# A change to a kernel

A Trainium2 kernel in raw Bass. Each change is traced through the code before it is run; then its result is given, and at the end why.

## The inputs

From the reference program:

~~~python
D_MODEL = 1024
BATCH = 1
SEQ = 512
DEPTH = 2
N_META = 16
EPS = 1e-6
A_HEADS = 4
A_WIDTH = D_MODEL
A_HEAD_DIM = A_WIDTH // A_HEADS
A_CHUNK = 64
B_WIDTH = D_MODEL
B_BLOCKS = 8
B_BLOCK_DIM = B_WIDTH // B_BLOCKS
B_CONV = 4
LRU_C = 8.0
C_HEADS = D_MODEL // 128
C_QK_DIM = D_MODEL // (2 * C_HEADS)
C_V_DIM = 2 * C_QK_DIM
ROT_DIM = C_QK_DIM // 4
ROPE_THETA = 500000.0
Q_BLOCK = 128
D_FF = 4 * D_MODEL
N_AB = (DEPTH + 1) // 2
N_C = DEPTH // 2
AB_SPLITS = [A_WIDTH, A_WIDTH, A_WIDTH, A_WIDTH, A_HEADS, A_HEADS, B_WIDTH, B_WIDTH]
AB_IN = sum(AB_SPLITS)
C_SPLITS = [C_HEADS * 2 * C_QK_DIM, C_HEADS * 2 * C_QK_DIM, C_HEADS * C_V_DIM]
C_IN = sum(C_SPLITS)
HEAD_DIM = 64
N_EVEN = (DEPTH + 1) // 2
N_ODD = DEPTH // 2
NORM_EPS = 1e-6
D_FF_2 = ((8 * D_MODEL // 3 + 255) // 256) * 256
POOL_WINDOWS = (2, 4, 8, 16)
POOL_GROUPS = len(POOL_WINDOWS)
POOL_WIDTH = D_MODEL // 4
POOL_GC = POOL_WIDTH // POOL_GROUPS
ATTN_Q_HEADS = (3 * D_MODEL // 4) // HEAD_DIM
def setup_inputs(seed=0):
    out = dict(first_inputs(seed))
    for name, value in second_inputs(seed + 1).items():
        if name != "x":
            out[name + "_2"] = value
    return out
def setup_inputs(seed=0):
    import zlib
    import numpy as np
    out = dict(_drawn_inputs(seed))
    spreads = {}
    factors = {'lru_b_r': 64.0,
     'lru_b_i': 52.262,
     'ev_sink_2': 8.0,
     'cv_dw_b_2': 6.577,
     'cv_ln_g_2': 4.577,
     'cv_ln_b_2': 26.56,
     'ssm_conv_b_2': 3.775,
     'ssm_D_2': 10.31,
     'ssm_norm_w_2': 5.222}
    for name, (base, spread) in spreads.items():
        noise = np.random.default_rng([zlib.crc32(name.encode()), seed]).standard_normal(out[name].shape)
        drawn = base * np.exp(spread * noise) if base else spread * noise
        out[name] = jnp.asarray(drawn.astype(out[name].dtype))
    for name, factor in factors.items():
        out[name] = (out[name] * factor).astype(out[name].dtype)
    return out
~~~

## The kernel

This version passes the check below. Parts that the changes do not touch are left out, as marked.

~~~python
import math
from contextlib import ExitStack
import numpy as np
import concourse.bass as bass
from concourse import mybir
P = 128
D = 1024
DT = D // P
META = 16
SEQ = 512
T1 = META + SEQ
T2 = SEQ
# ... lines 13 to 27 left out
SSM_HEADS, SSM_GROUPS = 16, 4
EPS = 1e-6
BIG = 1e30
CHUNKS = {}
# ... lines 32 to 35 left out
        CHUNKS[name] = n
# ... lines 37 to 62 left out
N_CHUNKS = CHUNKS["end"]
# ... lines 64 to 75 left out
NORMS = {}
# ... lines 77 to 79 left out
    for name, size in order:
        NORMS[name] = (q, base, size)
# ... lines 82 to 84 left out
def build(nc, xT, weights, vecs, mats, lru_w, pool_w, rope1, rope2, pool_inv, out):
    f32, f32r = mybir.dt.float32, mybir.dt.float32r
    ALU, ACT, AX = mybir.AluOpType, mybir.ActivationFunctionType, mybir.AxisListType
    tt, stt, ts = nc.vector.tensor_tensor, nc.vector.scalar_tensor_tensor, nc.vector.tensor_scalar
    mm = nc.tensor.matmul
    ctx = ExitStack()
    with ctx:
# ... lines 92 to 97 left out
        XH, XL = sb("x_hi", [P, DT, T1], f32r), sb("x_lo", [P, DT, T1], f32r)
        y_at = nc.sbuf_base
        YH, YL = sb("y_hi", [P, DT, T1], f32r), sb("y_lo", [P, DT, T1], f32r)
        XA = nc.alloc_sbuf_tensor_at("x_space", [P, 2 * DT * T1], f32, offset=x_at)
        YA = nc.alloc_sbuf_tensor_at("y_space", [P, 2 * DT * T1], f32, offset=y_at)
        RAW = sb("w_raw", [P, 4, DT * P])
# ... lines 104 to 109 left out
        ones = sb("ones", [P, P])
# ... lines 111 to 126 left out
        def area(at, tiles, width=T1):
            return AR[:, at * T1:at * T1 + tiles * width].rearrange("p (f t) -> p f t", t=width)
        G = ctx.enter_context(nc.psum_tensor("psum", [P, 8, 512], f32))
        GF = G[:, :, :].rearrange("p b n -> p (b n)")
        SCR = area(29, 6)
# ... lines 132 to 136 left out
        def vec(name, i=0, rows=P):
            return V[0:rows, VEC[name] + i:VEC[name] + i + 1]
# ... lines 139 to 142 left out
        high_ready, low_ready, low_by_dve = sem("high_ready"), sem("low_ready"), sem("low_by_dve")
# ... lines 144 to 151 left out
        sq_in, sum_in, var_in, std_in = sem("sq_in"), sem("sum_in"), sem("var_in"), sem("std_in")
        h_ready, h_high, h_low = sem("h_ready"), sem("h_high"), sem("h_low")
# ... lines 154 to 156 left out
        st = {k: sem(k) for k in (
            "lru_w", "lru_sp", "lru_xc", "lru_ps", "lru_sg", "lru_ex", "lru_v", "lru_sq", "lru_h", "lru_ge",
            "ml_gate", "ml_abs", "ml_m", "ml_em", "ml_tr", "ml_col", "ml_vt", "ml_vc", "ml_bc", "ml_bcc",
            "ml_s", "ml_dg", "ml_d", "ml_p", "ml_pv", "ml_h", "ml_sig", "ml_rc", "ml_og",
            "c_lam", "c_lex", "c_mask", "c_rot", "c_rope", "c_vt", "c_vc", "c_s", "c_mx", "c_e", "c_pd", "c_pt",
            "c_ptc", "c_pv", "c_o",
# ... lines 163 to 197 left out
            for c in range(count - 4 * full):
                step(full, c)
        def pieces(c0, c1):
            return [(a, b) for a, b in ((c0, min(c1, 512)), (max(c0, 512), c1)) if a < b]
# ... lines 202 to 208 stand in the diff
            if name == "oddp":
                slots5 = ([(RES_A[:, 2 * i, :], RES_A[:, 2 * i + 1, :]) for i in range(2)] +
                          [(RES_B[:, 2 * i, :], RES_B[:, 2 * i + 1, :]) for i in range(3)])
            for i in range(5):
                RESIDENT[n + 2 + i], FREE_AT[n + 2 + i] = slots5[i], n + (name in ("evenp", "oddp"))
            FREE_AT[n + 7] = n + 2
            if name in AFTER:
# ... lines 216 to 221 stand in the diff
            return WH[:, (n + c) % 2, :], WL[:, (n + c) % 2, :]
        def load_chunk(sp, n, slot):
            sp.dma_start(RAW[:, slot, :], weights[n]).then_inc(raw_loaded[slot], 16)
        BY_DVE = CHUNKS["xbc"] + 2, CHUNKS["o_out_g"] + 2
        def low_wait(eng, n, i=0, c=0):
            at = n + c + 1
            if BY_DVE[0] <= n + c < BY_DVE[1]:
                eng.wait_ge(low_by_dve, 4 * i + at - BY_DVE[0])
            elif n + c >= BY_DVE[1]:
                eng.wait_ge(low_ready, 4 * i + at - (BY_DVE[1] - BY_DVE[0]))
            else:
                eng.wait_ge(low_ready, 4 * i + at)
        def stream(sp):
# ... lines 235 to 248 left out
            loads(BY_DVE[1] + 4, N_CHUNKS)
        def split_high(act, n, i, c):
            act.wait_ge(raw_loaded[(n + c) % 4], 16 * (i + (n + c) // 4 + 1))
            at = n + 4 * i + c if isinstance(i, int) else None
            if at in FREE_AT:
# ... lines 254 to 268 stand in the diff
                        one(n, 0, 0)
                    at = b
            fours(pool, end - at, lambda i, c: one(at, i, c))
        def product(pe, n, count, hi, lo, kt=8, start=0, follow=False, parts=None):
            w = width(n)
            if start >= count:
                return
            if not start and not follow and parts is None:
                pe.wait_ge(psum_free, n + 4)
            def step(i, c, waits=False):
                low_wait(pe, n, i, c)
                pe.wait_ge(psum_free, 4 * i + n + c - slots(n) + 1 + 4)
                o = acc(n, c)
                banks = o.shape[1]
                wh, wl = weight_parts(n, i, c)
                last = None
                for k in range(kt):
                    if waits:
                        pe.wait_ge(h_low, parts + k + 1)
                    for p, (wt, x) in enumerate(((wh, hi), (wh, lo), (wl, hi))):
                        for a in range(banks):
                            last = mm(o[:, a, :], wt[:, k * P:k * P + P],
                                      x[:, k, a * (w // banks):(a + 1) * (w // banks)],
                                      start=(k == 0 and p == 0), stop=(k == kt - 1 and p == 2))
                last.then_inc(tile_done, 1)
            if parts is not None:
                step(0, 0, True)
                start = 1
            fours(pe, count, step, start=start)
        def act_idle(act, n, count, start=0):
            def step(i, c):
                if n + c + 2 + 4 * (i if isinstance(i, int) else 0) < N_CHUNKS:
                    split_high(act, n + 2, i, c)
            fours(act, count, step, peel=(n + count + 2 > N_CHUNKS), start=start)
# ... lines 303 to 308 left out
        def take_copy(dve, n, count, dst):
            w = width(n)
            take(dve, n, count, lambda ps, i, c: nc.vector.tensor_copy(toks(dst[:, 4 * i + c, 0:w], n), ps))
# ... lines 312 to 318 left out
        def take_scaled_add(dve, n, count, dst, w):
            def step(i, c):
                t = SCR[:, 4 + c % 2, 0:w]
                dve.drain()
                dve.wait_ge(tile_done, 4 * i + n + c + 1)
                tt(toks(t, n), acc(n, c), toks(RS[:, 0:w], n), ALU.mult).then_inc(psum_free, 1)
# ... lines 325 to 383 stand in the diff
        order += [(f"mlp1_{p}", f) for p, f in enumerate(FF1_PARTS)]
        def ffn_order(i):
            return [(f"ffn{i}_{p}", f) for p, f in enumerate(FF2_PARTS)]
        order += ffn_order(0) + [("e_pool", 2), ("e_attn", 6)] + ffn_order(1) + ffn_order(2)
        order += [("o_g", 4), ("ssm", 8)] + ffn_order(3)
        at = ready = 0
        for name, size in order:
            SPLIT_AT[name] = (at, size)
            READY_AT[name] = ready
            at += size
            if not (name.startswith(("mlp0_", "mlp1_", "ffn")) or name in ("e_attn", "o_g")):
                ready += size
        def split_end(name):
            return sum(SPLIT_AT[name])
# ... lines 398 to 403 left out
        CLOSES = list(CLOSING)
# ... lines 405 to 411 left out
        def gains(name, i):
            return [vec(name, 8 * i + f) for f in range(DT)]
# ... lines 414 to 416 left out
        def square(act, name, f, src, w):
            dst = ACC if f == 0 else SQ[f % 2]
            nc.scalar.activation(dst[:, 0:w], src, ACT.Square).then_inc(squared, 1)
# ... lines 420 to 426 left out
        def high_part(act, name, f, w):
            r = resid(not wide(name))[f]
            nc.scalar.activation(parts_of(name)[0][:, f, 0:w], r, ACT.Copy, scale=prep_gain(name, f)).then_inc(x_high, 1)
        def low_part(dve, name, f, w):
# ... lines 431 to 433 left out
            stt(lo[:, f, 0:w], r, prep_gain(name, f), hi[:, f, 0:w], ALU.mult, ALU.subtract).then_inc(x_low, 1)
# ... lines 435 to 449 left out
        def root_act(act, name, w):
            act.wait_ge(mean_ready, SUMS.index(name) + 1)
            n = len(token_tiles(w))
            nc.scalar.activation(SCOL[:, 0:n], VCOL[:, 0:n], ACT.Sqrt).then_inc(dev_ready, 1)
        def root_dve(dve, name, w, scale=1.0):
# ... lines 455 to 459 left out
            nc.vector.reciprocal(RCOL[:, 0:n], SCOL[:, 0:n]).then_inc(root_ready, 1)
        def scale_act(act, name, w, func):
            act.wait_ge(spread, SUMS.index(name) + 1)
            nc.scalar.activation(RS[:, 0:w], GF[:, 3072:3072 + w], func).then_inc(scale_ready, 1)
# ... lines 464 to 485 left out
        def half_passes(n, c, k, kt, hi, lo, h):
            wh, wl = weight_parts(n, 0, c)
# ... lines 488 to 536 left out
        def first_act(act, name, n, func=ACT.Copy):
# ... lines 538 to 541 left out
            else:
                act.wait_ge(wide_mean, WIDE_SUMS.index(name) + 1)
                nc.scalar.activation(DEV, VAR, ACT.Sqrt).then_inc(wide_dev, 1)
                split_high(act, n + 5, 0, 0)
        def first_dve(dve, name, n):
# ... lines 547 to 549 left out
            else:
                k = WIDE_SUMS.index(name)
                dve.wait_ge(wide_summed, 16 * (k + 1))
                ts(VAR, G[:, 4, :], 1.0 / D, EPS, ALU.mult, ALU.add).then_inc(wide_mean, 1)
# ... lines 554 to 588 left out
        def close_pe(pe, name, hi, lo, parts):
            stage, kt = CLOSING[name]
# ... lines 591 to 609 left out
        def close_act(act, name, src):
# ... lines 611 to 613 left out
            def tile_square(m):
# ... lines 615 to 619 left out
                nc.scalar.activation(dst[:, c], src[f][:, c], ACT.Square).then_inc(squared, 1)
            def root(h):
                act.wait_ge(mean_ready, sum_at(name, h) + 1)
                nc.scalar.activation(SCOL[:, 2 * h:2 * h + 2], VCOL[:, 2 * h:2 * h + 2], ACT.Sqrt).then_inc(dev_ready, 1)
            def part(m):
# ... lines 625 to 628 left out
                nc.scalar.activation(XH[:, f, c], r[f][:, c], ACT.Copy, scale=prep_gain(nxt, f)).then_inc(x_high, 1)
                if m > 3:
                    act.wait_ge(wide_summed, 16 * WIDE_SUMS.index(nxt) + m - 3)
                nc.scalar.activation(PREP_SQ[m % 4], r[f][:, c], ACT.Square).then_inc(prep_squared, 1)
# ... lines 633 to 659 left out
        def close_dve(dve, name, finish, y, g, scale):
# ... lines 661 to 680 left out
            def root(h):
                dve.wait_ge(dev_ready, sum_at(name, h) + 1)
                nc.vector.reciprocal(RCOL[:, 2 * h:2 * h + 2], SCOL[:, 2 * h:2 * h + 2]).then_inc(root_ready, 1)
            def update(m):
# ... lines 685 to 689 left out
                if y is None:
                    stt(r[f][:, c], r[f][:, c], g[f], ps, ALU.mult, ALU.mult).then_inc(updated, 1)
# ... lines 692 to 697 left out
            def low(m):
# ... lines 699 to 702 left out
                stt(XL[:, f, c], r[f][:, c], prep_gain(nxt, f), XH[:, f, c], ALU.mult, ALU.subtract).then_inc(x_low, 1)
# ... lines 704 to 731 left out
        def heads_pe(pe, heads, size, base, bc, w, beside=None):
# ... lines 733 to 736 left out
            for h in range(heads):
                pe.wait_ge(hn_sq, base + size * (h + 1))
# ... lines 739 to 745 left out
            pe.wait_ge(hn_rec, 1 if base == 0 else 2)
# ... lines 747 to 759 left out
        def heads_act(act, name, src, heads, size, base, bc, hi, w, beside=None):
            cols = len(token_tiles(w)) * heads
            for i in range(heads * size):
                if i >= 4:
                    act.wait_ge(hn_sum, bc + (i - 4) // size + 1)
                nc.scalar.activation(HSQ[i % 4][:, 0:w], src[:, i, 0:w], ACT.Square).then_inc(hn_sq, 1)
            if beside:
                beside(1)
            act.wait_ge(hn_var, 1 if base == 0 else 2)
            nc.scalar.activation(HDEV[:, 0:cols], HVAR[:, 0:cols], ACT.Sqrt).then_inc(hn_dev, 1)
# ... lines 770 to 777 left out
        def heads_dve(dve, name, src, heads, size, dims, g, base, bc, hi, lo, w, beside=None, floor=None):
# ... lines 779 to 782 left out
            if floor is None:
                ts(HVAR[:, 0:cols], G[:, 4, 0:cols], 1.0 / dims, EPS, ALU.mult, ALU.add).then_inc(hn_var, 1)
            else:
                stt(HVAR[:, 0:cols], G[:, 4, 0:cols], 1.0 / dims, floor, ALU.mult, ALU.add).then_inc(hn_var, 1)
            dve.wait_ge(hn_dev, 1 if base == 0 else 2)
            nc.vector.reciprocal(HCOL[:, 0:cols], HDEV[:, 0:cols]).then_inc(hn_rec, 1)
# ... lines 789 to 791 left out
            def make(i):
                h = i // size
                if i % size == 0:
                    dve.wait_ge(hn_bc, bc + h + 1)
                last = stt(SCR[:, 2 + i % 2, 0:w], src[:, i, 0:w], g[i], GF[:, HB[h % 2]:HB[h % 2] + w],
                           ALU.mult, ALU.mult).then_inc(h_ready, 1)
            make(0)
            for i in range(n):
# ... lines 800 to 803 left out
                dve.wait_ge(h_high, SPLIT_AT[name][0] + i + 1)
                last = tt(lo[:, i, 0:w], SCR[:, 2 + i % 2, 0:w], hi[:, i, 0:w], ALU.subtract).then_inc(h_low, 1)
# ... lines 806 to 822 left out
        def mlp_act(act, l):
            w = width(CHUNKS[f"mlp{l}_up0"])
            first_act(act, f"mlp{l}", CHUNKS[f"mlp{l}_up0"], ACT.Square)
            for p, f in enumerate(FF1_PARTS):
                n = CHUNKS[f"mlp{l}_up{p}"]
                def hidden(i, c):
                    act.wait_ge(psum_free, 4 * i + n + c + 1 + 4)
                    nc.scalar.activation(YH[:, 4 * i + c, 0:w], SCR[:, 2 + c % 2, 0:w], ACT.Square).then_inc(h_high, 1)
# ... lines 831 to 842 left out
        def mlp_dve(dve, l):
# ... lines 844 to 846 left out
            for p, f in enumerate(FF1_PARTS):
                n, s = CHUNKS[f"mlp{l}_up{p}"], SPLIT_AT[f"mlp{l}_{p}"][0]
                def step(i, c):
                    dve.wait_ge(tile_done, 4 * i + n + c + 1)
                    ps = acc(n, c)
                    ts(toks(SCR[:, 2 + c % 2, 0:w], n), ps, 0.0, None, ALU.max).then_inc(psum_free, 1)
# ... lines 853 to 855 left out
                    dve.wait_ge(h_high, 4 * i + s + c + 1)
                    tt(YL[:, 4 * i + c, 0:w], SCR[:, c % 2, 0:w], YH[:, 4 * i + c, 0:w], ALU.subtract).then_inc(h_low, 1)
# ... lines 858 to 889 left out
        def ffn_act(act, i):
            first_act(act, f"f{i}", CHUNKS[f"ffn{i}_up0"])
            for p, f in enumerate(FF2_PARTS):
                n = CHUNKS[f"ffn{i}_up{p}"]
                def work(j, c):
# ... lines 895 to 898 left out
                    else:
                        nc.scalar.activation(YH[:, 2 * j + c // 2, 0:T2], SCR[:, c // 2, 0:T2],
                                             ACT.Copy).then_inc(h_high, 1)
# ... lines 902 to 911 left out
        def ffn_dve(dve, i):
            first_dve(dve, f"f{i}", CHUNKS[f"ffn{i}_up0"])
            for p, f in enumerate(FF2_PARTS):
                n, (s, _) = CHUNKS[f"ffn{i}_up{p}"], SPLIT_AT[f"ffn{i}_{p}"]
                u = i * sum(FF2_PARTS) + sum(FF2_PARTS[:p])
                def step(j, c):
# ... lines 918 to 920 left out
                    if c % 2 == 0:
                        tt(SCR[:, 2 + c // 2, 0:T2], acc(n, c)[:, 0, :], RS[:, 0:T2], ALU.mult).then_inc(psum_free, 1)
# ... lines 923 to 926 left out
                    dve.wait_ge(h_high, 2 * j + s + c // 2 + 1)
                    tt(YL[:, 2 * j + c // 2, 0:T2], SCR[:, c // 2, 0:T2], YH[:, 2 * j + c // 2, 0:T2],
                       ALU.subtract).then_inc(h_low, 1)
# ... lines 930 to 966 left out
        def lru_act(act):
# ... lines 968 to 977 left out
            for f in range(DT):
# ... lines 979 to 984 left out
                nc.scalar.activation(IG, GF[:, 3072:3072 + T1], ACT.Sigmoid,
                                     bias=vec("b_i", f)).then_inc(st["lru_sg"], 1)
# ... lines 987 to 991 left out
                nc.scalar.activation(VV, UU, ACT.Sqrt, scale=-1.0).then_inc(st["lru_sq"], 1)
                act.wait_ge(h_ready, READY_AT["lru"] + f + 1)
                nc.scalar.activation(XH[:, f, :], SCR[:, 2 + f % 2, :], ACT.Copy).then_inc(h_high, 1)
# ... lines 995 to 1010 left out
        def lru_dve(dve):
# ... lines 1012 to 1020 left out
            ts(DECAY, SM[:, 8:16], -LRU_C, None, ALU.mult).then_inc(st["lru_sp"], 1)
# ... lines 1022 to 1030 left out
            for f in range(DT):
# ... lines 1032 to 1034 left out
                stt(UU, UU, 1.0, TH, ALU.add, ALU.mult).then_inc(st["lru_v"], 1)
# ... lines 1036 to 1047 left out
                tt(SCR[:, 2 + f % 2, :], UU, GATE[:, f, :], ALU.mult).then_inc(h_ready, 1)
                dve.drain()
                dve.wait_ge(h_high, SPLIT_AT["lru"][0] + f + 1)
                tt(XL[:, f, :], SCR[:, 2 + f % 2, :], XH[:, f, :], ALU.subtract).then_inc(h_low, 1)
# ... lines 1052 to 1060 left out
        QA, KA, VF = area(0, 8), area(8, 8), area(26, 8)
# ... lines 1062 to 1074 left out
        def vt_act(act, done, copied, vt, rest):
            for f in range(DT):
# ... lines 1077 to 1080 left out
                nc.scalar.activation(rest[0:META, P * f:P * f + P], GF[0:META, bank + 512:bank + 640],
                                     ACT.Copy).then_inc(copied, 1)
# ... lines 1083 to 1142 left out
        def mlstm_act(act):
# ... lines 1144 to 1153 left out
            for h in range(A_HEADS):
# ... lines 1155 to 1158 left out
                nc.scalar.activation(EMB, GF[:, 1024:1024 + T1], ACT.Copy).then_inc(st["ml_bcc"], 1)
# ... lines 1160 to 1168 left out
                nc.scalar.activation(RC, GF[:, 1024:1024 + T1], ACT.Abs).then_inc(st["ml_sig"], 1)
# ... lines 1170 to 1178 left out
        def mlstm_dve(dve):
            for s, row, bias in (("gi", GI, "i_bias"), ("gf", GX, "f_bias")):
# ... lines 1181 to 1183 left out
                ts(row, row, vec(bias, 0, A_HEADS), None, ALU.add).then_inc(psum_free, 1)
# ... lines 1185 to 1200 left out
            ts(RL, RL, -1.0, 88.0, ALU.mult, ALU.min).then_inc(st["ml_m"], 1)
# ... lines 1202 to 1204 left out
            nc.vector.tensor_copy(ACOL[0:META, 16:20], GF[0:META, 2064:2068]).then_inc(st["ml_col"], 1)
# ... lines 1206 to 1244 left out
        T_BANK, O_BANK = 6, 7
# ... lines 1246 to 1263 left out
        def rot_pe(pe, f):
            src = (QA, KA)[f // DT]
# ... lines 1266 to 1272 left out
        def rope_dve(dve, f):
            src = (QA, KA)[f // DT][:, f % DT, :]
# ... lines 1275 to 1279 left out
            tt(src, ROT_W[0], ROT_W[1], ALU.add).then_inc(st["c_rope"], 1)
# ... lines 1281 to 1287 left out
        def values_act(act, f):
# ... lines 1289 to 1291 left out
            nc.scalar.activation(VT_META[0:META, P * f:P * f + P], G[0:META, O_BANK, 0:P],
                                 ACT.Copy).then_inc(st["c_vc"], 1)
        def diff_pe(pe):
# ... lines 1295 to 1309 left out
            def scores(n):
# ... lines 1311 to 1320 left out
                for c in range(2):
                    bank, k0, _ = score_parts(n, c)[-1]
# ... lines 1323 to 1356 left out
        def diff_act(act):
# ... lines 1358 to 1378 left out
            for n, (h, i) in enumerate(C_UNITS):
# ... lines 1380 to 1386 left out
                src = G[0:META, T_BANK, 384:512] if i < 3 else G[0:META, O_BANK, 0:P]
                nc.scalar.activation(PT_META[:, P * i:P * i + P], src, ACT.Copy).then_inc(st["c_ptc"], 1)
# ... lines 1389 to 1481 left out
        def even_pe(pe):
# ... lines 1483 to 1534 left out
            def values(u):
                p, n = E_UNITS[u]
                b0, b1 = band(n)
                copied(pe, u)
                if n == 0:
                    if p >= 2:
                        pe.wait_ge(h_low, SPLIT_AT["e_attn"][0] + p - 1)
                    else:
                        pe.wait_ge(h_ready, READY_AT["e_pool"] + 1 + p)
                for c in range(2):
                    kv = (2 * p + c) // GROUP
                    for b in range(b0, b1 + 1):
                        last = mm(G[:, 6 + p % 2, P * n + HD * c:P * n + HD * c + HD],
                                  EPT[u % 2][:, c, P * (b - b0):P * (b - b0) + P], EVT[:, b, HD * kv:HD * kv + HD],
                                  start=(b == b0), stop=(b == b1))
                if n == NB - 1:
                    last.then_inc(st["e_pv"], 1)
# ... lines 1552 to 1588 left out
        def even_act(act):
# ... lines 1590 to 1592 left out
            for f in range(2):
                act_idle(act, CHUNKS["ev"] + f, 1)
                for i in range(2):
                    act.wait_ge(st["e_dup"], 2 * f + i + 1)
                    nc.scalar.activation(KD[:, 2 * f + i, 0:T2], G[:, 4 + i, :], ACT.Copy).then_inc(st["e_kd"], 1)
            for f in range(6):
                act_idle(act, CHUNKS["eq"] + f, 1)
                if f < 2:
                    act.wait_ge(st["e_vt"], f + 1)
                    nc.scalar.activation(EVT[:, :, P * f:P * f + P],
                                         G[:, 6 + f, :].rearrange("p (j m) -> p j m", m=P), ACT.Copy).then_inc(st["e_vc"], 1)
            def exponents(u):
# ... lines 1605 to 1609 left out
                for c in range(2):
                    at = 2 * u + c
# ... lines 1612 to 1619 left out
            def pair_high(p):
                act.wait_ge(st["e_ot"], p + 1)
                nc.scalar.activation(YH[:, 2 + p, 0:T2], G[:, 6 + p % 2, :], ACT.Copy).then_inc(h_high, 1)
            split_act(act, "e_pool", [YH[:, f, 0:T2] for f in range(2)], T2)
            exponents(0)
            for u, (p, n) in enumerate(E_UNITS):
# ... lines 1626 to 1628 left out
                if n in (0, 3):
                    act.wait_ge(st["e_pt"], u + 1)
                    nc.scalar.activation(EPT[u % 2][:, :, 0:w], G[:, 4:6, 0:w], ACT.Copy).then_inc(st["e_ptc"], 1)
# ... lines 1632 to 1635 left out
        def even_dve(dve):
# ... lines 1637 to 1705 left out
            def pair_low(p):
                dve.wait_ge(h_high, SPLIT_AT["e_attn"][0] + p + 1)
                tt(YL[:, 2 + p, 0:T2], G[:, 6 + p % 2, :], YH[:, 2 + p, 0:T2], ALU.subtract).then_inc(h_low, 1)
            dve.wait_ge(st["e_pm"], 1)
            for f in range(2):
                ts(SCR[:, 2 + f, 0:T2], G[:, 6 + f, :], vec("pool_scale", f), None, ALU.mult).then_inc(h_ready, 1)
# ... lines 1712 to 1714 left out
            for f in range(2):
                dve.wait_ge(h_high, SPLIT_AT["e_pool"][0] + f + 1)
                tt(YL[:, f, 0:T2], SCR[:, 2 + f, 0:T2], YH[:, f, 0:T2], ALU.subtract).then_inc(h_low, 1)
# ... lines 1718 to 1731 left out
            close_dve(dve, "evenp", lambda ps, f, c: nc.vector.tensor_copy(YF[:, f, c], ps), YF, gains("norm_w_2", 3), 1.0)
        XBC = area(0, 16)
        XST = AR[:, 16 * T1:16 * T1 + 4 * D].rearrange("p (j m) -> p j m", m=D)
        DTR = AR[0:32, 24 * T1:24 * T1 + T2]
        def columns(at, *shape):
            n = math.prod(shape)
            flat = AR[:, 25 * T1 + at:25 * T1 + at + n]
# ... lines 1739 to 1741 left out
        NDH = 2 * SSM_HEADS
        DTC, DTE, DTZ, DTW = (columns(128 * i, 4, NDH) for i in range(4))
        LDT, SE, COLB = (columns(512 + 128 * i, 4, NDH) for i in range(3))
        CS, OF, RK = columns(896, 3, 4, SSM_HEADS), columns(1088, 3, 2, SSM_HEADS), columns(1184, 3, NDH)
# ... lines 1746 to 1749 left out
        STG, CV = area(31, 2), area(33, 2)
        GP = YA[:, 0:4 * (T2 + CONV_K - 1)].rearrange("p (f t) -> p f t", t=T2 + CONV_K - 1)
        SZ = [YA[:, DT * T1 * i + 2176 + T2 * f:DT * T1 * i + 2176 + T2 * f + T2] for i in range(2) for f in range(4)]
        CO = [YA[:, (DT + f) * T1:(DT + f) * T1 + T2] for f in range(4)]
# ... lines 1754 to 1759 stand in the diff
        CBS = XA[:, 3 * D:5 * D].rearrange("p (j t) -> p j t", j=4)
        CBD = [XA[:, 5 * D + T2 * i:5 * D + T2 * (i + 1)].rearrange("p (j m) -> p j m", j=4) for i in range(2)]
        OM = [XA[:, 6 * D + T2 * i:6 * D + T2 * (i + 1)].rearrange("p (j m) -> p j m", j=4) for i in range(2)]
        GSQ = XA[:, 7 * D:7 * D + T2]
        YOFF = [ROPE[:, 0, 0:T2], ROPE[:, 1, 0:T2], ACC[:, 0:T2]]
        HG = SSM_HEADS // SSM_GROUPS
# ... lines 1766 to 1773 left out
        def odd_pe(pe):
            first_halves(pe, "odd", CHUNKS["ga"])
            product(pe, CHUNKS["ga"], 4, XH, XL, start=3)
            product(pe, CHUNKS["gb"], 4, XH, XL, follow=True)
            product(pe, CHUNKS["dt"], 1, XH, XL, follow=True)
            for c in range(16):
                product(pe, CHUNKS["xbc"] + c, 1, XH, XL, follow=True)
# ... lines 1781 to 1841 left out
            def decays(h):
# ... lines 1843 to 1846 left out
                for a, m in enumerate((mask_gb, mask_b)):
                    bank = 2 * (h % 2) + a
                    mm(G[:, bank, :], SELB[0:96, SSM_HEADS * a + h:SSM_HEADS * a + h + 1].broadcast_to([96, P]), SRB[0:96, :],
# ... lines 1850 to 1853 left out
            def from_states(f):
                g, c0 = f // 2, P * (f % 2)
                pe.wait_ge(st["o_oe"], 3 * (g + 1))
                if f >= 2:
                    pe.wait_ge(st["o_yd"], f - 1)
                for j in range(NB):
# ... lines 1860 to 1865 stand in the diff
            pe.wait_ge(st["o_gc"], 1)
            for f in range(4):
                last = mm(G[:, 6, :], ones[:, :], CO[f], start=(f == 0), stop=(f == 3))
            last.then_inc(st["o_mu"], 1)
            carried(0)
            for f in range(4):
                pe.wait_ge(sq_in, f + 1)
                mm(G[:, 7, :], ones[:, :], GSQ, start=(f == 0), stop=(f == 3)).then_inc(sum_in, 1)
            for h in range(SSM_HEADS):
                g = h // HG
                if h % HG == 1 and g + 1 < SSM_GROUPS:
                    scores(g + 1)
                if h % HG == 3 and g + 1 < SSM_GROUPS:
                    carried(g + 1)
                if h == 2:
# ... lines 1881 to 1886 stand in the diff
                              XST[:, j, HP * h:HP * h + HP], OM[h % 2][:, j, :], start=False, stop=(j == NB - 1))
# ... lines 1888 to 1896 stand in the diff
            def step(i, c):
                split_high(act, CHUNKS["gb"] + 2, i, c)
                act.wait_ge(psum_free, 4 * i + CHUNKS["gb"] + c + 1 + 4)
                nc.scalar.activation(SB_[:, 4 * i + c, 0:T2], SB_[:, 4 * i + c, 0:T2],
                                     ACT.Sigmoid).then_inc(st["o_sl"], 1)
            fours(act, 4, step)
            act_idle(act, CHUNKS["dt"], 1)
            act.wait_ge(st["o_gp"], 1)
            def activated(c):
                act.wait_ge(st["o_cv"], c + 1)
                nc.scalar.activation(XBC[:, c, 0:T2], CV[:, c % 2, 0:T2], ACT.Silu).then_inc(st["o_si"], 1)
            for c in range(16):
                split_high(act, CHUNKS["xbc"] + 2, 0, c)
# ... lines 1910 to 1925 left out
                nc.scalar.activation(CV[:, c % 2, 0:T2], STG[:, c % 2, 0:T2], ACT.Identity, bias=vec("sconv_b", c),
                                     scale=vec("sconv_w", c)).then_inc(st["o_ft"], 1)
# ... lines 1928 to 1930 left out
            def x_copy(f):
                act.wait_ge(st["o_xt"], f + 1)
                nc.scalar.activation(XST[:, :, P * f:P * f + P],
                                     G[:, 5 + f % 2, :].rearrange("p (j m) -> p j m", m=P), ACT.Copy).then_inc(st["o_xc"], 1)
# ... lines 1935 to 1941 left out
            def score_copies(g):
                if g:
                    act.wait_ge(st["o_of"], 3 * g)
                for j in range(NB):
# ... lines 1946 to 1951 left out
                    nc.scalar.activation(CBD[g % 2][:, j, :], G[:, b, P * j:P * j + P], ACT.Copy).then_inc(st["o_cc"], 1)
            def decays(h):
# ... lines 1954 to 1957 left out
                for a in range(2):
                    for j in range(NB):
                        last = nc.scalar.activation(w[:, a, j, :], G[:, 2 * (h % 2) + a, P * j:P * j + P], ACT.Exp,
                                                    bias=COLB[:, j, SSM_HEADS * a + h:SSM_HEADS * a + h + 1])
# ... lines 1962 to 1967 left out
            for f in range(4):
                if f:
                    act.wait_ge(sum_in, f)
                nc.scalar.activation(GSQ, CO[f], ACT.Square).then_inc(sq_in, 1)
            act.wait_ge(var_in, 1)
            nc.scalar.activation(SCR[:, 5, 0:T2], SCR[:, 4, 0:T2], ACT.Sqrt).then_inc(std_in, 1)
            for h in range(2, SSM_HEADS):
# ... lines 1975 to 1977 left out
                if h == 7:
                    act.wait_ge(st["o_g"], 1)
                    for f in range(4):
                        nc.scalar.activation(CO[f], CO[f], ACT.Silu, bias=vec("ln_b", f))
                    act.drain()
# ... lines 1983 to 1993 stand in the diff
            take_scaled(dve, CHUNKS["ga"], 4, GA)
            take_scaled(dve, CHUNKS["gb"], 4, SB_)
            dve.wait_ge(tile_done, CHUNKS["dt"] + 1)
            tt(DTR, acc(CHUNKS["dt"], 0)[0:32, 0, :], RS[0:32, 0:T2], ALU.mult).then_inc(psum_free, 1)
# ... lines 1998 to 2005 left out
            for f in range(4):
                last = ts(CO[f], GP[:, f, 0:T2], vec("dw_w", f), vec("dw_b", f), ALU.mult, ALU.add)
# ... lines 2008 to 2010 left out
            ts(TRI, mask_ge, 1.0, 0.0, ALU.add, ALU.max)
# ... lines 2012 to 2071 left out
            def low_weights(n):
                dve.wait_ge(high_ready, n + 1)
                tt(WL[:, n % 2, :], RAW[:, n % 4, :], WH[:, n % 2, :], ALU.subtract).then_inc(low_by_dve, 1)
# ... lines 2075 to 2115 left out
            def finish(f):
# ... lines 2117 to 2120 left out
                tt(XBC[:, f, 0:T2], XBC[:, f, 0:T2], SZ[f], ALU.mult).then_inc(st["o_z"], 1)
# ... lines 2122 to 2131 left out
            dve.wait_ge(sum_in, 4)
            ts(SCR[:, 4, 0:T2], G[:, 7, :], 1.0 / 512, EPS, ALU.mult, ALU.add).then_inc(var_in, 1)
            for h in range(SSM_HEADS):
# ... lines 2135 to 2142 left out
                if h == 0:
                    dve.wait_ge(std_in, 1)
                    nc.vector.reciprocal(SCR[:, 4, 0:T2], SCR[:, 5, 0:T2])
                if h == 1:
                    dve.drain()
                    for f in range(4):
                        last = stt(CO[f], CO[f], vec("ln_g", f), SCR[:, 4, 0:T2], ALU.mult, ALU.mult)
                    last.then_inc(st["o_g"], 1)
                if h == 10:
                    for f in range(4):
                        dve.wait_ge(h_high, SPLIT_AT["o_g"][0] + f + 1)
                        tt(YL[:, f, 0:T2], CO[f], YH[:, f, 0:T2], ALU.subtract).then_inc(h_low, 1)
                if h % HG == 1 and g + 1 < SSM_GROUPS:
                    scaled_rows(g + 1)
                if h % HG == 3 and g + 1 < SSM_GROUPS:
                    dve.wait_ge(st["o_y"], h)
                    from_carried(g + 1)
                if h % 2 == 0 and h:
                    finish(h // 2 - 1)
# ... lines 2162 to 2173 stand in the diff
        @block.sync
        def _(sp):
            sp.dma_start(V[:, :], vecs).then_inc(vecs_loaded, 16)
            for f in range(DT):
                sp.dma_start(H[:, f, :], xT[P * f:P * f + P, :]).then_inc(x_loaded[f], 16)
                if f < 4:
                    load_chunk(sp, f, f)
            for dst, src in ((ident[:, :], mats[:, 0, :]), (LRU_W, lru_w), (MATS[:, :, :], mats[:, 1:9, :]),
                             (PW[:, :, :], pool_w), (ROPE[:, :, :], rope1)):
                sp.dma_start(dst, src).then_inc(const_loaded, 16)
# ... lines 2184 to 2190 left out
        def _(pool):
            pool_stream(pool, 0, BY_DVE[0])
            pool_stream(pool, BY_DVE[1], N_CHUNKS)
        @block.scalar
        def _(act):
            act.wait_ge(vecs_loaded, 16)
            for f in range(DT):
# ... lines 2198 to 2202 left out
                if f < 2:
                    split_high(act, 0, 0, f)
# ... lines 2205 to 2217 left out
        def _(dve):
            nc.vector.memset(ones[:, :], 1.0).then_inc(ones_ready, 1)
# ... lines 2220 to 2241 left out
        def _(pe):
# ... lines 2243 to 2265 left out
def pack_weights(x):
# ... lines 2267 to 2278 left out
    for l in range(2):
        at = 0
# ... lines 2281 to 2288 left out
    for i in range(4):
        g, u, d = (x[f"ffn_w_{s}_2"][i // 2, i % 2] for s in ("gate", "up", "down"))
        at = 0
# ... lines 2292 to 2333 left out
    for base in (0, 64):
# ... lines 2335 to 2337 left out
    for base in (0, 64):
# ... lines 2339 to 2342 left out
        for base in (0, 64):
# ... lines 2344 to 2357 left out
        for base in (0, 64):
# ... lines 2359 to 2390 left out
~~~

## The check

Each version is built for the chip and then run in the instruction-level simulator with its race detector on. The run must end, and the outputs must be finite and agree with the reference within bounds. A version can fail by a data race, a semaphore race, a deadlock, NaN or inf, wrong values, a read of memory that it has not written, or a refusal by the build. The simulator fills memory that was never written with NaN and refuses most reads of bytes that still belong to an earlier tile.

## Change 1, to the kernel above

~~~diff
--- before.py
+++ after.py
@@ -202,7 +202,7 @@
         AFTER = {"final": "f0", "f0p": "even", "evenp": "f1", "f1p": "f2", "f2p": "odd", "oddp": "f3"}
         CLOSING = {"final": ("mlp1_down3", 8), "f0p": ("ffn0_down2", 6), "evenp": ("e_out", 8), "f1p": ("ffn1_down2", 6),
                    "f2p": ("ffn2_down2", 6), "oddp": ("o_out_y", 8), "f3p": ("ffn3_down2", 6)}
-        RESIDENT, FREE_AT = {}, {}
+        RESIDENT, FREE_AT, SPLIT_COLS = {}, {}, {}
         for name, (stage, _) in CLOSING.items():
             n = CHUNKS[stage]
             slots5 = [(RES[:, 2 * i, :], RES[:, 2 * i + 1, :]) for i in range(5)]
@@ -216,6 +216,10 @@
                 FREE_AT[n + 8], FREE_AT[n + 13] = n + 1, n + 8
                 for i in range(4):
                     RESIDENT[n + 9 + i], FREE_AT[n + 9 + i] = slots5[i], n + 3 + i
+        for n in range(CHUNKS["o_out_g"] + 2, CHUNKS["o_out_y"]):
+            SPLIT_COLS[n] = 4 * P
+        ALONE = [(CHUNKS[stage] + 2, min(CHUNKS[stage] + 13, N_CHUNKS)) for stage, _ in CLOSING.values()]
+        ALONE = sorted(ALONE + [(CHUNKS["o_out_g"] + 2, CHUNKS["o_out_y"])])
         def weight_parts(n, i=0, c=0):
             if isinstance(i, int) and n + 4 * i + c in RESIDENT:
                 return RESIDENT[n + 4 * i + c]
@@ -254,15 +258,16 @@
                 act.wait_ge(tile_done, FREE_AT[at])
             elif n + c >= 2:
                 act.wait_ge(tile_done, 4 * i + n + c - 1)
-            nc.scalar.activation(weight_parts(n, i, c)[0], RAW[:, (n + c) % 4, :], ACT.Copy).then_inc(high_ready, 1)
+            w = SPLIT_COLS.get(at, DT * P)
+            nc.scalar.activation(weight_parts(n, i, c)[0][:, 0:w], RAW[:, (n + c) % 4, 0:w], ACT.Copy).then_inc(high_ready, 1)
         def pool_stream(pool, begin, end):
             def one(n, i, c):
                 pool.wait_ge(high_ready, 4 * i + n + c + 1)
                 wh, wl = weight_parts(n, i, c)
-                nc.gpsimd.tensor_tensor(wl, RAW[:, (n + c) % 4, :], wh, ALU.subtract).then_inc(low_ready, 1)
+                w = SPLIT_COLS.get(n + 4 * i + c, DT * P) if isinstance(i, int) else DT * P
+                nc.gpsimd.tensor_tensor(wl[:, 0:w], RAW[:, (n + c) % 4, 0:w], wh[:, 0:w], ALU.subtract).then_inc(low_ready, 1)
             at = begin
-            for stage, _ in CLOSING.values():
-                a, b = CHUNKS[stage] + 2, min(CHUNKS[stage] + 13, N_CHUNKS)
+            for a, b in ALONE:
                 if begin <= a and b <= end:
                     fours(pool, a - at, lambda i, c: one(at, i, c))
                     for n in range(a, b):
@@ -325,59 +330,11 @@
                 dve.drain()
                 tt(dst[:, 4 * i + c, 0:w], dst[:, 4 * i + c, 0:w], t, ALU.add)
             fours(dve, count, step)
-        def norm_act(act, name, srcs, w, beside=None, before=None):
-            q, base, size = NORMS[name]
-            for f, src in enumerate(srcs):
-                if before:
-                    act.wait_ge(before, f + 1)
-                if base + f >= 2:
-                    act.wait_ge(sum_in, base + f - 1)
-                nc.scalar.activation(SCR[:, (base + f) % 2, 0:w], src, ACT.Square).then_inc(sq_in, 1)
-            if beside:
-                beside()
-            act.wait_ge(var_in, q + 1)
-            nc.scalar.activation(SCR[:, 5, 0:w], SCR[:, 4, 0:w], ACT.Sqrt).then_inc(std_in, 1)
-        def norm_pe(pe, name, w):
-            q, base, size = NORMS[name]
-            if q:
-                pe.wait_ge(var_in, q)
-            for f in range(size):
-                pe.wait_ge(sq_in, base + f + 1)
-                last = None
-                for a, b in pieces(0, w):
-                    last = mm(GF[:, 2048 + a:2048 + b], ones[:, :], SCR[:, (base + f) % 2, a:b],
-                              start=(f == 0), stop=(f == size - 1))
-                last.then_inc(sum_in, 1)
-        def norm_dve_stats(dve, name, w, dims):
-            q, base, size = NORMS[name]
-            dve.wait_ge(sum_in, base + size)
-            dve.drain()
-            ts(SCR[:, 4, 0:w], GF[:, 2048:2048 + w], 1.0 / dims, EPS, ALU.mult, ALU.add).then_inc(var_in, 1)
-            dve.wait_ge(std_in, q + 1)
-            nc.vector.reciprocal(SCR[:, 4, 0:w], SCR[:, 5, 0:w])
-            dve.drain()
         def split_act(act, name, his, w, start=0):
             for f, hi in enumerate(his, start):
                 tmp = SCR[:, 2 + f % 2, 0:w]
                 act.wait_ge(h_ready, READY_AT[name] + f + 1)
                 nc.scalar.activation(hi, tmp, ACT.Copy).then_inc(h_high, 1)
-        def norm_split_dve(dve, srcs, gains, his, los, w, base):
-            n = len(srcs)
-            def make(f):
-                stt(SCR[:, 2 + f % 2, 0:w], srcs[f], gains[f], SCR[:, 4, 0:w], ALU.mult,
-                    ALU.mult).then_inc(h_ready, 1)
-            make(0)
-            if n > 1:
-                make(1)
-            for f in range(n):
-                dve.wait_ge(h_high, base + f + 1)
-                if f < 2:
-                    dve.drain()
-                tt(los[f], SCR[:, 2 + f % 2, 0:w], his[f], ALU.subtract).then_inc(h_low, 1)
-                if f + 2 < n:
-                    dve.drain()
-                    make(f + 2)
-            dve.drain()
         SPLIT_AT, READY_AT = {}, {}
         order = [("lru", 8), ("mh", 8)]
         order += [(f"mlp0_{p}", f) for p, f in enumerate(FF1_PARTS)] + [("ch", 8)]
@@ -1754,6 +1711,7 @@
         GA, SB_ = area(0, 4), area(4, 4)
         MU = RS[:, 0:T2]
         YO = area(8, 8)
+        YSQ = [YO[:, f, 0:T2] for f in range(DT)]
         W = [AR[:, 29 * T1 + 2 * T2 * i:29 * T1 + 2 * T2 * (i + 1)].rearrange("p (a j m) -> p a j m", a=2, m=P)
              for i in range(2)]
         XS = XA[:, 0:3 * D].rearrange("p (k j m) -> p k j m", k=3, j=4)
@@ -1860,6 +1818,9 @@
                     srcs = ([YOFF[j - 1][:, c0:c0 + P]] if j else []) + ([YOFF[j][:, 256 + c0:256 + c0 + P]] if j < 3 else [])
                     for q, y in enumerate(srcs):
                         mm(G[:, 6 + f % 2, P * j:P * j + P], y, ident[:, :], start=(j == 0 and q == 0), stop=False)
+            def squares_pe(f):
+                pe.wait_ge(sq_in, 4 + f + 1)
+                mm(G[:, 4, :], ones[:, :], YSQ[f], start=(f == 0), stop=(f == DT - 1)).then_inc(sum_in, 1)
             scores(0)
             decays(0)
             decays(1)
@@ -1881,6 +1842,9 @@
                     pe.wait_ge(var_in, 1)
                 if h % 2 == 0:
                     from_states(h // 2)
+                if h == SSM_HEADS - 1:
+                    for f in range(6):
+                        squares_pe(f)
                 pe.wait_ge(st["o_m"], h + 1)
                 for j in range(NB):
                     last = mm(G[64 * (h % 2):64 * (h % 2) + 64, 6 + (h // 2) % 2, P * j:P * j + P],
@@ -1888,9 +1852,9 @@
                 last.then_inc(st["o_y"], 1)
                 if h + 2 < SSM_HEADS:
                     decays(h + 2)
-            product(pe, CHUNKS["o_out_g"], 4, YH, YL, kt=4, follow=True)
-            norm_pe(pe, "ssm", T2)
-            product(pe, CHUNKS["o_out_g"] + 4, 4, YH, YL, kt=4, follow=True)
+            squares_pe(6)
+            squares_pe(7)
+            product(pe, CHUNKS["o_out_g"], 8, YH, YL, kt=4, follow=True)
             close_pe(pe, "oddp", XH, XL, SPLIT_AT["ssm"][0])
         def odd_act(act):
             first_act(act, "odd", CHUNKS["ga"])
@@ -1983,11 +1947,15 @@
                     for f in range(4):
                         nc.scalar.activation(YH[:, f, 0:T2], CO[f], ACT.Copy).then_inc(h_high, 1)
             n = CHUNKS["o_out_g"]
-            act_idle(act, n, 2)
-            norm_act(act, "ssm", [XBC[:, f, 0:T2] for f in range(DT)], T2, lambda: act_idle(act, n + 2, 2), st["o_z"])
-            act_idle(act, n + 4, 2)
-            split_act(act, "ssm", [XH[:, f, 0:T2] for f in range(DT)], T2)
-            act_idle(act, n + 6, 2)
+            for f in range(DT):
+                act.wait_ge(st["o_z"], f + 1)
+                nc.scalar.activation(YSQ[f], XBC[:, f, 0:T2], ACT.Square).then_inc(sq_in, 1)
+            act.wait_ge(var_in, 2)
+            nc.scalar.activation(SCR[:, 5, 0:T2], SCR[:, 4, 0:T2], ACT.Sqrt).then_inc(std_in, 1)
+            for f in range(DT):
+                split_high(act, n + f + 2, 0, 0)
+                act.wait_ge(h_ready, READY_AT["ssm"] + f + 1)
+                nc.scalar.activation(XH[:, f, 0:T2], SCR[:, 2 + f % 2, 0:T2], ACT.Copy).then_inc(h_high, 1)
             close_act(act, "oddp", [YO[:, f, 0:T2] for f in range(DT)])
         def odd_dve(dve):
             first_dve(dve, "odd", CHUNKS["ga"])
@@ -2162,12 +2130,26 @@
             finish(DT - 1)
             dve.drain()
             n = CHUNKS["o_out_g"]
-            take_copy(dve, n, 4, YO)
-            norm_dve_stats(dve, "ssm", T2, D)
-            norm_split_dve(dve, [XBC[:, f, 0:T2] for f in range(DT)], gains("ssm_norm", 0),
-                           [XH[:, f, 0:T2] for f in range(DT)], [XL[:, f, 0:T2] for f in range(DT)], T2,
-                           SPLIT_AT["ssm"][0])
-            take_copy(dve, n + 4, 4, YO[:, 4:8, :])
+            dve.wait_ge(sum_in, 4 + DT)
+            ts(SCR[:, 4, 0:T2], G[:, 4, :], 1.0 / D, EPS, ALU.mult, ALU.add).then_inc(var_in, 1)
+            take_copy(dve, n, 1, YO)
+            dve.wait_ge(std_in, 2)
+            nc.vector.reciprocal(SCR[:, 4, 0:T2], SCR[:, 5, 0:T2])
+            dve.drain()
+            def normed(f):
+                stt(SCR[:, 2 + f % 2, 0:T2], XBC[:, f, 0:T2], vec("ssm_norm", f), SCR[:, 4, 0:T2], ALU.mult,
+                    ALU.mult).then_inc(h_ready, 1)
+            normed(0)
+            normed(1)
+            for f in range(DT):
+                if f + 1 < DT:
+                    take_copy(dve, n + f + 1, 1, YO[:, f + 1:f + 2, :])
+                dve.drain()
+                dve.wait_ge(h_high, SPLIT_AT["ssm"][0] + f + 1)
+                tt(XL[:, f, 0:T2], SCR[:, 2 + f % 2, 0:T2], XH[:, f, 0:T2], ALU.subtract).then_inc(h_low, 1)
+                if f + 2 < DT:
+                    dve.drain()
+                    normed(f + 2)
             dve.drain()
             close_dve(dve, "oddp", lambda ps, f, c: tt(YO[:, f, c], ps, YO[:, f, c], ALU.add), YO, gains("norm_w_2", 9), 1.0)
         CONST_LOADS = 16 * 5
~~~

### Trace

1. The hunks, in order.
 - `SPLIT_COLS`: a new dict holding `4 * P` for chunks `o_out_g + 2` to `o_out_y - 1`.
 - `ALONE`: the sorted list of unrolled pool windows, with `(o_out_g + 2, o_out_y)` added.
 - `split_high` and `one`: `WH`, `WL` and `RAW` are sliced to `0:w`.
 - `norm_act`, `norm_pe`, `norm_dve_stats` and `norm_split_dve` are removed.
 - `YSQ` is a view of `YO = area(8, 8)`.
 - PE: `squares_pe` into bank 4; six calls at h = 15, two after the loop; then one product of 8.
 - ACT: eight squares, one root, then eight pairs of weight split and `XH` copy.
 - DVE: statistics first, then interleaved `take_copy`, `normed` and low parts. Semaphores, among others: `sq_in`, `sum_in`, `var_in`, `std_in`, `h_ready`, `h_high`, `h_low`, `tile_done`, `psum_free`.

2. Narrowed splits. With n = `o_out_g`, chunks n+2 to n+7 are split over 512 columns. Their only product is `product(pe, CHUNKS["o_out_g"], 8, YH, YL, kt=4, ...)`, which reads `wt[:, k * P:k * P + P]` for k = 0..3, ending at column 512. Chunks n and n+1 keep full width, as do `o_out_y` onward. Could ACT and Pool disagree on width? ACT calls `split_high(act, n + f + 2, 0, 0)`, so `at` is an int; Pool reaches the window through `one(n, 0, 0)`, also ints. Both take 512.

3. Pool windows. The second stream begins at `BY_DVE[1] = o_out_g + 2`, equal to the new a, so `fours(pool, a - at, ...)` gets count 0. The visible tail `for c in range(count - 4 * full)` runs no step for full = 0; the body of `fours` above it is left out. Then six chunks run alone, `at = o_out_y`, and the next window starts two later. Each chunk still gives exactly one `low_ready`, so `low_wait` keeps its numbers. Sorting is what puts the new window ahead of oddp's.

4. Semaphore bases. The layer norm of the four `CO` tiles uses `sq_in` 1..4, `sum_in` 1..4, `var_in` 1 and `std_in` 1. New: `squares_pe(f)` waits `4 + f + 1`, that is 5..12; DVE waits `sum_in` 12; ACT waits `var_in` 2; DVE waits `std_in` 2. One ACT increment per square and one PE increment per matmul give exactly these totals.

5. Does `YSQ` destroy live data? `XBC = area(0, 16)` and `YO = area(8, 8)`, so `YSQ[f]` lies on `XBC[:, 8 + f]`. PE's last score and carry work is `scores(3)` at h = 9 and `carried(3)` at h = 11. ACT issues the squares only after its loop `for h in range(2, SSM_HEADS)`; the exponent work for head 15 needs PE's `decays(15)`, issued after h = 13. The Trainium skill's TensorE page says matmuls start and complete in program order, so those PE reads are over. The waits inside ACT's `decays` are left out. The square sources are tiles 0..7, disjoint from tiles 8..15, each covered by `act.wait_ge(st["o_z"], f + 1)`.

6. Is `YSQ[0]` overwritten by `take_copy(dve, n, 1, YO)` before PE reads it? DVE waits `sum_in` 12 first, after all eight square matmuls. The later copies to `YO[1..7]` come after the same wait. The old `sum_in` throttle in `norm_act` guarded a two-slot ring; eight separate slots do not need it.

7. Bank 4. `squares_pe(0)` overwrites it with start=True at h = 15. Could DVE still read carried results there? `from_carried(3)` runs in DVE's h = 11 trip. PE has already passed `pe.wait_ge(st["o_m"], h + 1)` at h = 14, a value of 15, which follows DVE's head 14 (the increment is in left-out lines). ACT's score copies precede its squares on its own strict FIFO. The accumulation stays open from f = 0 to 7 while other matmuls use bank 7 only. The Trainium skill's PSUM page puts first-matmul clearing at one 2 KiB bank, so the sums survive.

8. Does a product tile land on bank 4 while DVE reads it? `acc` is left out. The old order had `norm_pe` write bank 4, `GF[:, 2048:...]`, between the two halves of these same eight tiles, with no `psum_free` wait of its own; the tiles keep their accumulators. Banks 6 and 7 are done too: `squares_pe(7)` needs `o_z` 8, after `finish(7)`. Banks 0..3 were read by ACT before head 15's `o_m` 16. The removed `var_in` wait protected nothing further, because h = 2 already waits for `var_in` 1.

9. Deadlock at h = 15? PE needs `sq_in` 10, hence `o_z` 6. `finish(5)` runs at DVE h = 12, fed by PE heads 10 and 11. ACT's squares follow head 15's exponents, so DVE can still form OM for 15. PE then finishes head 15, DVE does `finish(7)`, and squares 6 and 7 follow. No cycle.

10. The tail by hand.
 - Tiles n and n+1 need no new ACT split: the old `act_idle(act, n, 2)` began with chunk n+2 too.
 - DVE takes tile n, gets `std_in` 2, forms `normed(0)` and `normed(1)`.
 - ACT f = 0: the split of n+2 waits `tile_done` n+1, then `h_ready` 1 (relative) and `XH[0]`.
 - DVE f = 0: takes n+1, waits `h_high` 1, writes `XL[0]`, forms `normed(2)`.
 - Middle, f = 3: DVE takes n+4, whose split was ACT's f = 2, needing `h_ready` 2 before it; both exist. ACT f = 3 needs `normed(3)`, made at DVE f = 1.
 - Last, f = 7: ACT splits n+9 after `tile_done` n+8, then uses `normed(7)` from DVE f = 5. DVE has already taken n+7 at f = 6.
 The eight copies return `psum_free` steadily, and the splits cover n+2..n+9, the old set. No circular wait.

11. Scratch reuse. `SCR[:, 4]` is written by the statistics, read by ACT under `var_in` 2, and overwritten by the reciprocal only after `std_in` 2; a `dve.drain()` precedes `normed`. `SCR[:, 2 + f % 2]` is rewritten for f+2 after `h_high` f+1 and a drain behind the low subtraction. SCR 2 and 3 overlie `W`, whose head-15 use on DVE is over.

12. `XH` and `XL` overlie `XS`, `CBS`, `CBD`, `OM` and `GSQ` in `XA`. Could the first `XH[0]` copy hit a live operand? ACT is past `var_in` 2, which follows `sum_in` 12, which follows PE's last OM matmul in order. DVE's own `XL` writes follow the same wait. Every `XH` and `XL` output's operands are SBUF fp32 or fp32r at partition 0, and Pool touches no PSUM.

13. `YH` and `YL` for the eight products: DVE's h = 10 low parts precede its later `o_m` increments, which PE waited on; `YH` precedes them through `h_high`. `close_pe` keeps its base `SPLIT_AT["ssm"][0]`, and h_low still totals eight.

14. Weighing: no printed line yields a fault. The riskiest new access is `YSQ` on the B and C tiles of `XBC`, closed by ACT's position after head 15's exponents and PE order; its later overwrite is closed by `dve.wait_ge(sum_in, 4 + DT)`. Residual risk lies in the hidden bodies of `fours`, `acc` and the odd-layer waits. The forecast is a pass.

Verdict before the run: it passes the check (chance of passing: 86 in 100).

### Result

The version deadlocked.

~~~text
DeadlockException: Deadlock detected!
simulate(): machine quiescent with 20 timeline(s) still parked — deadlock:
  core 0 I-10745: parked on SemWait { wait: SyncWait { sync_type: semaphore, id: 118, ant_name: Some("tile_done"), wait_mode: sem_ge_imm, wait_value: Some(488), wait_reg: None }, receive_overhead_ns: 7 }
  core 0 I-27766: parked on SemWait { wait: SyncWait { sync_type: semaphore, id: 117, ant_name: Some("low_by_dve"), wait_mode: sem_ge_reg, wait_value: None, wait_reg: Some("PE_tmp_27762") }, receive_overhead_ns: 12 }
  core 0 I-29589: parked on SemWait { wait: SyncWait { sync_type: semaphore, id: 116, ant_name: Some("low_ready"), wait_mode: sem_ge_reg, wait_value: None, wait_reg: Some("SP_tmp_205") }, receive_overhead_ns: 0 }
  core 0 I-4636: parked on SemWait { wait: SyncWait { sync_type: semaphore, id: 118, ant_name: Some("tile_done"), wait_mode: sem_ge_imm, wait_value: Some(488), wait_reg: None }, receive_overhead_ns: 8 }
  core 0 I-542: parked on SemWait { wait: SyncWait { sync_type: semaphore, id: 115, ant_name: Some("high_ready"), wait_mode: sem_ge_imm, wait_value: Some(490), wait_reg: None }, receive_overhead_ns: 35 }
[cut]
~~~

## Trying a fix

The printed part of the message (it is cut) has a wait on `low_by_dve`, register `PE_tmp_27762`, on PE. Two waits need `tile_done` 488 and one needs `high_ready` 490. With n = `o_out_g` = 483 they fit one stop: DVE taking tile n+4, ACT splitting chunk n+6, Pool behind that split. `product(pe, CHUNKS["o_out_g"], 8, ...)` likely makes `fours` run `step` twice with a register i. `low_wait` chooses its semaphore by `n + c` alone. At i = 1, c = 0 that is n, below `BY_DVE[1]` = n+2, so PE asks `low_by_dve` for `4 + n + 1 - BY_DVE[0]`, three above the `BY_DVE[1] - BY_DVE[0]` increments it ever gets; chunk n+4 is Pool's. The merged product set this off. The repair can base the second four at n+4. Splitting the call does that locally; `low_wait` cannot branch on a register. No other printed product crosses `BY_DVE[1]` beyond its first four.

~~~diff
--- before.py
+++ after.py
@@ -1855,5 +1855,6 @@
             squares_pe(6)
             squares_pe(7)
-            product(pe, CHUNKS["o_out_g"], 8, YH, YL, kt=4, follow=True)
+            product(pe, CHUNKS["o_out_g"], 4, YH, YL, kt=4, follow=True)
+            product(pe, CHUNKS["o_out_g"] + 4, 4, YH, YL, kt=4, follow=True)
             close_pe(pe, "oddp", XH, XL, SPLIT_AT["ssm"][0])
         def odd_act(act):
~~~

The first four tiles again choose `low_by_dve` for c = 0, 1 and `low_ready` for c = 2, 3. The second four, based at n+4, use only `low_ready`, with values 3 to 6 above its count before chunk n+2, all supplied by Pool. Tile and semaphore totals stay the same, and both calls stood in the passing version. The remaining risk is a race or order fault in the later tiles or `close_pe`, hidden until now. A pass is likely. Chance of passing: 87 in 100.

The patched version passed the check.

The pass confirms that the wait chosen for the second four tiles was the fault; the patched version was not run on a chip. The patch cures it and adds no wait beyond those the tiles need. It gives up only the single call of 8: the statistics still come before all eight tiles, and the narrowed splits stay. That `fours` runs two trips with a register was a guess at left-out lines; the register wait on `low_by_dve` in the message fits it, but the register's value is not printed. No other printed product needs mending.

## Why change 1 failed

`low_wait` is right only where, for a given c, the chunk `n + 4 * i + c` of every trip lies in the same range of the branch as `n + c`: the branch tests `n + c`, while the thresholds add `4 * i`. The semaphore that it picks must be the one of the engine that makes that chunk's low part. Before the change the calls of 4 at n and n + 4 kept this true. A chip would hang too if, as the bounds in `BY_DVE` say, `low_by_dve` is raised once for each chunk from `BY_DVE[0]` to `BY_DVE[1] - 1`: no order of execution then brings the missing increments. The calls of `low_weights` that raise it are in left-out lines, and nothing was run on a chip.

The trace in hindsight. Step 3 went wrong: "Each chunk still gives exactly one `low_ready`, so `low_wait` keeps its numbers." It counted the increments, which are right, but never evaluated `low_wait` with the new arguments. Step 10 repeated the omission: it followed ACT and VectorE by hand at f = 0, 3 and 7 and declared "No circular wait", while TensorE's own product was not run at i = 1. Its sentence "The eight copies return `psum_free` steadily" is false: DVE parks before it takes tile n + 4, which TensorE never makes.

Putting n = `o_out_g`, i = 1, c = 0 into the printed branch test would have shown the wrong semaphore. Step 1 listed the merging, and step 2 examined it only for the columns it reads, not for its waits. Step 14's claim that no printed line yields a fault falls with it. The trace named no second fault, and the patched version showed none.

To carry over. When two loop calls are merged into one with a larger count, evaluate each helper's branch condition at every trip after the first: here `low_wait` picked its semaphore from `n + c` while its thresholds used `4 * i + n + c`.
